# A change to a kernel

A Trainium2 kernel in raw Bass. Each change is traced through the code before it is run; then its result is given, and at the end why.

## The inputs

From the reference program:

~~~python
D_MODEL = 2048
BATCH = 1
SEQ = 256
DEPTH = 2
MIX_WIDTH = D_MODEL
SWA_WIDTH = MIX_WIDTH // 2
DN_WIDTH = MIX_WIDTH - SWA_WIDTH
HEAD_DIM = 64
N_Q_HEADS = SWA_WIDTH // HEAD_DIM
KV_GROUP = 8
N_KV_HEADS = N_Q_HEADS // KV_GROUP
WINDOW = 128
BLOCK = 128
ROPE_THETA = 10000.0
DN_HEAD_DIM = 128
DN_HEADS = DN_WIDTH // DN_HEAD_DIM
CONV_WIDTH = 4
CHUNK = 64
N_EXPERTS = 16
N_GROUPS = 4
EXPERTS_PER_GROUP = N_EXPERTS // N_GROUPS
TOP_K = 2
D_EXPERT = D_MODEL // 4
ALPHA = (2 * DEPTH) ** 0.25
BETA_INIT = (8 * DEPTH) ** -0.25
LN_EPS = 1e-5
RMS_EPS = 1e-6
SWA_KV_DIM = N_KV_HEADS * HEAD_DIM
DN_QKV_DIM = 3 * DN_WIDTH
PROJ_SIZES = (SWA_WIDTH, SWA_KV_DIM, SWA_KV_DIM, DN_QKV_DIM, DN_WIDTH, DN_HEADS, DN_HEADS)
PROJ_DIM = sum(PROJ_SIZES)
kernel_name = "hymba_swa_sink_gdn_grouped_moe_deepnorm"
_drawn_inputs = setup_inputs
def setup_inputs(seed: int = 0) -> dict:
    key = jax.random.key(seed)
    ks = jax.random.split(key, 20)
    f32 = jnp.float32
    def nrm(k, shape, scale):
        return jax.random.normal(k, shape, f32) * scale
    x = nrm(ks[0], (BATCH, SEQ, D_MODEL), 1.0)
    positions = jnp.broadcast_to(jnp.arange(SEQ, dtype=jnp.int32), (BATCH, SEQ))
    w_in = nrm(ks[1], (DEPTH, D_MODEL, PROJ_DIM), D_MODEL ** -0.5)
    attn_sinks = nrm(ks[2], (DEPTH, N_Q_HEADS), 0.5)
    conv_w = nrm(ks[3], (DEPTH, CONV_WIDTH, DN_QKV_DIM), CONV_WIDTH ** -0.5)
    a_log = jnp.log(jax.random.uniform(ks[4], (DEPTH, DN_HEADS), f32, 1.0, 16.0))
    dt = jnp.exp(jax.random.uniform(ks[5], (DEPTH, DN_HEADS), f32, math.log(1e-3), math.log(1e-1)))
    dt_bias = dt + jnp.log(-jnp.expm1(-dt))
    dn_norm_w = 1.0 + nrm(ks[6], (DEPTH, DN_HEAD_DIM), 0.02)
    w_out = nrm(ks[7], (DEPTH, MIX_WIDTH, D_MODEL), MIX_WIDTH ** -0.5 * BETA_INIT)
    ln1_g = 1.0 + nrm(ks[8], (DEPTH, D_MODEL), 0.02)
    ln1_b = nrm(ks[9], (DEPTH, D_MODEL), 0.02)
    router_w = nrm(ks[10], (D_MODEL, N_EXPERTS), D_MODEL ** -0.5)
    router_bias = nrm(ks[11], (N_EXPERTS,), 0.01)
    w_gate = nrm(ks[12], (DEPTH, N_EXPERTS, D_MODEL, D_EXPERT), D_MODEL ** -0.5)
    w_up = nrm(ks[13], (DEPTH, N_EXPERTS, D_MODEL, D_EXPERT), D_MODEL ** -0.5)
    w_down = nrm(ks[14], (DEPTH, N_EXPERTS, D_EXPERT, D_MODEL), D_EXPERT ** -0.5 * BETA_INIT)
    ln2_g = 1.0 + nrm(ks[15], (DEPTH, D_MODEL), 0.02)
    ln2_b = nrm(ks[16], (DEPTH, D_MODEL), 0.02)
    return {"x": x, "positions": positions, "w_in": w_in, "attn_sinks": attn_sinks,
            "conv_w": conv_w, "a_log": a_log, "dt_bias": dt_bias, "dn_norm_w": dn_norm_w,
            "w_out": w_out, "ln1_g": ln1_g, "ln1_b": ln1_b, "router_w": router_w,
            "router_bias": router_bias, "w_gate": w_gate, "w_up": w_up, "w_down": w_down,
            "ln2_g": ln2_g, "ln2_b": ln2_b}
def setup_inputs(seed=0):
    import zlib
    import numpy as np
    out = dict(_drawn_inputs(seed))
    spreads = {}
    factors = {'attn_sinks': 4.108, 'dn_norm_w': 3.969}
    for name, (base, spread) in spreads.items():
        noise = np.random.default_rng([zlib.crc32(name.encode()), seed]).standard_normal(out[name].shape)
        drawn = base * np.exp(spread * noise) if base else spread * noise
        out[name] = jnp.asarray(drawn.astype(out[name].dtype))
    for name, factor in factors.items():
        out[name] = (out[name] * factor).astype(out[name].dtype)
    return out
~~~

## The kernel

This version passes the check below. Parts that the changes do not touch are left out, as marked.

~~~python
from contextlib import ExitStack
import numpy as np
import concourse.bass as bass
from concourse import mybir
F32 = mybir.dt.float32
F32R = mybir.dt.float32r
I32 = mybir.dt.int32
ACT = mybir.ActivationFunctionType
ALU = mybir.AluOpType
AX = mybir.AxisListType
P = 128
WINDOW = 128
# ... lines 13 to 15 left out
RMS_EPS = 1e-6
N_GROUPS = 4
SLOTS = 64
# ... lines 19 to 22 left out
        self.sem, self.per = sem, per
    def at(self, turn, n):
        return turn * self.per + n
# ... lines 26 to 28 left out
    def do(self, ins):
        self.n += 1
        return ins.then_inc(self.counted.sem, 1)
    def sync(self):
        self.eng.wait_ge(self.counted.sem, self.counted.at(self.turn, self.n))
    def link(self, ins):
        self.do(ins)
        self.sync()
# ... lines 37 to 44 left out
def trunk(nc, x_in, positions, w_in, attn_sinks, conv_w, a_log, dt_bias, dn_norm_w, w_out, ln1_g, ln1_b,
# ... lines 46 to 49 left out
    KC = D // P
    n_q = attn_sinks.shape[1]
    q_dim = n_q * HEAD_DIM
    n_dn = a_log.shape[1]
    dk = dn_norm_w.shape[1]
    dn_dim = n_dn * dk
# ... lines 56 to 64 left out
    ALPHA = float((2 * depth) ** 0.25)
    HALF = n_dn // 2
    PANEL = 512
    PIECE = 4 * PANEL
    assert (T, NT, KC, HALF * P, FC) == (2 * P, 2, 16, PANEL, 4) and n_kv == 2 and dk == P
    off_kv = q_dim
    off_dn = q_dim + 2 * kv_dim
    off_z = off_dn + 3 * dn_dim
    off_ab = off_z + dn_dim
    assert 2 * n_dn == 16 and n_exp == 16
    IN_PANELS = [("q", 0), ("q", PANEL), ("kv", off_kv)]
    IN_PANELS += [("dn", off_dn + which * dn_dim + half * PANEL) for half in range(2) for which in range(3)]
    IN_PANELS += [("z", off_z), ("z", off_z + PANEL)]
    N_IN = len(IN_PANELS)
    N_OUT = D // PANEL
    MIX_PIECES = 4 * (N_IN + N_OUT)
    ORDER = [(i, j) for i in range(N_IN) for j in range(4)]
    ORDER += [(i, j) for i in (N_IN, N_IN + 1) for j in range(2)]
    ORDER += [(i, j) for j in (2, 3) for i in (N_IN, N_IN + 1)]
    ORDER += [(i, j) for i in (N_IN + 2, N_IN + 3) for j in range(4)]
    assert len(ORDER) == MIX_PIECES
# ... lines 86 to 91 stand in the diff
    PAIR_COUNTED = PAIR_PIECES - 2
    assert MIX_PIECES % RING == 0 and PAIR_PIECES == 2 * EXP_SLOTS
    MIX_USES = MIX_PIECES // RING
    LEVELS = P.bit_length() - 1
    N_FLAGS = 3 * n_exp
    AB_AT, TAPS_AT, COLS_AT = T, T + 64, T + 64 + 12 * n_dn
    assert COLS_AT + 2 * depth * KC <= PANEL
    ctx = ExitStack()
    with ctx:
        def sb(name, shape, dt=F32):
            return ctx.enter_context(nc.sbuf_tensor(name, shape, dt))
        def signal(name, per):
            return Signal(ctx.enter_context(nc.semaphore(name)), per)
        ring = sb("ring", [P, RING, PIECE])
        x_nat = sb("x_nat", [P, NT, D])
# ... lines 107 to 113 left out
        probs = region_a[:, 0:6144].rearrange("p (h k) -> p h k", h=n_q)
# ... lines 115 to 119 left out
        blocks = [slice(0, BLK), slice(BLK, P)]
# ... lines 121 to 133 left out
        qkv_t = region_b[:, :].rearrange("p (f w h t) -> p f w h t", f=2, w=3, h=HALF)
# ... lines 135 to 147 left out
        k_t = sb("k_t", [P, n_kv, T])
        v_rot = sb("v_rot", [P, 2 * PANEL])
        rot_a = v_rot[:, 0:PANEL]
        rot_b = v_rot[:, PANEL:2 * PANEL]
        conv_sq = sb("conv_sq", [P, 4 * PANEL])
        conv_y = conv_sq[:, 0:2 * PANEL].rearrange("p (a c) -> p a c", a=2)
        square = conv_sq[:, 2 * PANEL:].rearrange("p (a c) -> p a c", a=2)
        prob_t = sb("prob_t", [P, 4, 3 * P])
        prob_flat = prob_t[:, :, :].rearrange("p a c -> p (a c)")
        xg_half = [region_a[:, 6144:7168], prob_flat[:, 0:1024]]
        w_ab = prob_flat[:, 0:KC * 32].rearrange("p (k n) -> p k n", k=KC)
        ab_part = prob_flat[:, KC * 32:KC * 32 + T]
        logit_part = prob_flat[:, 0:2 * P].rearrange("p (t s) -> p t s", t=NT)
        pick2 = prob_flat[:, 1024:1024 + 2 * P].rearrange("p (t s) -> p t s", t=NT)
# ... lines 162 to 167 stand in the diff
        def state(h):
            return prob_t[:, 2 + h // 2, (h % 2) * P:(h % 2 + 1) * P]
        ident = sb("ident", [P, P])
        tri = sb("tri", [P, P])
        tri_strict = sb("tri_strict", [P, P])
        ones = sb("ones", [P, P])
        level_mask = sb("level_mask", [P, LEVELS - 1, BLK])
        pair_mask = sb("pair_mask", [P, BLK])
        ident_c = sb("ident_c", [P, BLK])
        level_full = region_a[:, 0:LEVELS * P].rearrange("p (v c) -> p v c", v=LEVELS)
        pair_full = region_a[:, LEVELS * P:(LEVELS + 1) * P]
        win_mask = sb("win_mask", [P, 3 * P])
        slot_id = sb("slot_id", [P, P])
        before = sb("before", [P, EPG, EPG])
        flag_exp = sb("flag_exp", [P, N_FLAGS])
        flag_off = sb("flag_off", [P, N_FLAGS])
        extra_id = sb("extra_id", [P, EXTRA])
        iota_i = sb("iota_i", [P, P], I32)
        inv_freq = sb("inv_freq", [P, HEAD_DIM // 2])
        cos_t = sb("cos_t", [P, NT, HEAD_DIM // 2])
        sin_t = sb("sin_t", [P, NT, HEAD_DIM // 2])
        ang = v_rot[:, 0:4 * NT * HEAD_DIM // 2].rearrange("p (a t f) -> p a t f", a=4, t=NT)
        pos_i = sb("pos_i", [P, NT], I32)
        pos_f = sb("pos_f", [P, NT])
# ... lines 192 to 197 stand in the diff
        b_rout = sb("b_rout", [P, n_exp])
        sinks = sb("sinks", [P, n_q])
        a_log_b = sb("a_log_b", [P, n_dn])
        dt_b = sb("dt_b", [P, n_dn])
        dn_w = sb("dn_w", [P, P])
        taps_nat = sb("taps_nat", [4 * 3 * n_dn, P])
        taps = sb("taps", [P, 4 * 3 * n_dn])
        mx = sb("mx", [P, NT, n_q])
        sink_e = sb("sink_e", [P, NT, n_q])
        row_sum = sb("row_sum", [P, NT, n_q])
        gates = sb("gates", [P, 10, NT, n_dn])
        g_nat = sb("g_nat", [P, NT, n_dn])
        beta = sb("beta", [P, NT, n_dn])
        gc = sb("gc", [P, 3, n_dn])
# ... lines 212 to 239 left out
        bank = [ctx.enter_context(nc.psum_tensor(f"bank{i}", [P, PANEL], F32)) for i in range(8)]
        consts = signal("consts", 0)
        pool_steps = signal("pool_steps", 0)
# ... lines 243 to 265 left out
        ab_act = signal("ab_act", 3)
        ab_dve = signal("ab_dve", 2)
        g_ready = signal("g_ready", 1)
        roped = signal("roped", 3)
        tq_done = signal("tq_done", 5)
        tq_read = signal("tq_read", 5)
        score_done = signal("score_done", n_q)
        score_read = signal("score_read", n_q)
        max_ready = signal("max_ready", 1)
        exp_done = signal("exp_done", 1)
        probs_ready = signal("probs_ready", 1)
        pt_done = signal("pt_done", n_q)
        pt_read = signal("pt_read", n_q)
        pv_done = signal("pv_done", n_q)
        pv_read = signal("pv_read", n_q // 2)
# ... lines 281 to 288 stand in the diff
        gc_act = signal("gc_act", 1)
        factors_ready = signal("factors_ready", 1)
        rows_ready = signal("rows_ready", 1)
        rows_turned = signal("rows_turned", 1)
        rows_read = signal("rows_read", 1)
        spread_done = signal("spread_done", 4)
        decay_arg = signal("decay_arg", 4)
        decay_exp = signal("decay_exp", 4)
        pair_done = signal("pair_done", 4)
        pair_read = signal("pair_read", 4)
        kv_done = signal("kv_done", 4)
        kv_read = signal("kv_read", 4)
        lt_done = signal("lt_done", 2 * LEVELS)
        masked_ready = signal("masked_ready", 2 * (LEVELS - 1))
        tlt_done = signal("tlt_done", 2 * (LEVELS - 1))
# ... lines 304 to 320 left out
        shift_ready = signal("shift_ready", 2)
        cols_loaded = signal("cols_loaded", 0)
        cols_read = signal("cols_read", 0)
        final_steps = signal("final_steps", 0)
        final_ready = signal("final_ready", 0)
        acc_ready = signal("acc_ready", 1)
        ln_done = signal("ln_done", 4)
        part_done = signal("part_done", 2)
        part_read = signal("part_read", 2)
        logit_done = signal("logit_done", 1)
        logit_exp = signal("logit_exp", 1)
        member_ready = signal("member_ready", 1)
        rank_done = signal("rank_done", 1)
        route_ready = signal("route_ready", 1)
        route_seen = signal("route_seen", 1)
# ... lines 336 to 342 stand in the diff
        gateup_done = signal("gateup_done", 2)
        scat_put = signal("scat_put", 8)
        scat_added = signal("scat_added", 8)
        scat_ready = signal("scat_ready", 1)
        silu_ready = signal("silu_ready", 1)
        hid_ready = signal("hid_ready", 1)
        hidt_done = signal("hidt_done", 1)
        hidt_read = signal("hidt_read", 1)
        down_done = signal("down_done", 4)
        hi_ready = signal("hi_ready", 4)
        y_ready = signal("y_ready", 4)
        stored = signal("stored", 0)
        w_in_v = w_in.rearrange("l (k p) n -> l p k n", p=P)
        w_out_v = w_out.rearrange("l (k p) n -> l p k n", p=P)
        w_gate_v = w_gate.rearrange("l e (p j k) f -> (l e) p j (k f)", p=P, k=4)
# ... lines 358 to 366 left out
        def _(pool):
# ... lines 368 to 374 left out
            for i in range(HEAD_DIM // 2):
                f = np.float32(1.0) / np.power(np.float32(ROPE_THETA), np.float32(2 * i / HEAD_DIM))
                s.do(pool.memset(inv_freq[:, i:i + 1], float(f)))
# ... lines 378 to 380 left out
            s.do(pool.memset(ones[:, :], 1.0))
            s.do(pool.memset(tri[:, :], 0.0))
            s.do(pool.memset(tri_strict[:, :], 0.0))
            s.do(pool.memset(level_full[:, :, :], 0.0))
            s.do(pool.memset(win_mask[:, :], -1e30))
            s.do(pool.memset(pair_full[:, :], 0.0))
            s.do(pool.memset(sum_groups[:, :], 0.0))
            s.do(pool.memset(sum_ab[:, :], 0.0))
            s.do(pool.memset(before[:, :, :], 0.0))
            s.do(pool.memset(flag_off[:, :], 0.0))
            s.do(pool.memset(gate_rows[:, :, :], 0.0))
            s.do(pool.memset(pairs_f[:, :], 0.0))
            s.do(pool.memset(slot_of[:, :, :], -1.0))
            s.do(pool.memset(gate_of[:, :, :], 0.0))
            s.do(pool.memset(zero[:, :], 0.0))
# ... lines 396 to 401 stand in the diff
            for a in range(4):
                select(sum_groups[:, :], ALU.not_equal, 1.0, -32 * a, [[-1, n_exp]])
                select(sum_ab[:, :], ALU.not_equal, 1.0, -32 * a - 16, [[-1, 2 * n_dn]])
            for j in (0, 2):
                own = win_mask[:, j * P:(j + 1) * P]
                s.link(pool.affine_select(out=own, in_=own, compare_op=ALU.is_gt, fill=0.0, base=0,
                                          pattern=[[1, P]], channel_multiplier=-1))
            select(win_mask[:, P:2 * P], ALU.is_ge, 0.0, 0, [[-1, P]])
            for lev in range(LEVELS - 1):
                b = 1 << lev
                m = level_full[:, lev, :].rearrange("p (n j i) -> p n j i", j=2, i=b)[:, :, 0, :]
                nb = P // (2 * b)
                s.link(pool.memset(m, -1.0))
                s.link(pool.affine_select(out=m, in_=m, compare_op=ALU.is_ge, fill=0.0, base=-b,
# ... lines 416 to 421 left out
            for rows in blocks:
                s.do(pool.tensor_copy(level_mask[rows, :, :], level_full[rows, 0:LEVELS - 1, rows]))
                s.do(pool.tensor_copy(pair_mask[rows, :], pair_full[rows, rows]))
                s.do(pool.tensor_copy(ident_c[rows, :], ident[rows, rows]))
# ... lines 426 to 428 left out
            for tau in range(3):
                s.do(pool.memset(flag_off[:, tau * n_exp:(tau + 1) * n_exp], float(SLOTS * (tau + 1))))
# ... lines 431 to 437 left out
        def _(sp):
# ... lines 439 to 475 left out
            for l in range(depth):
# ... lines 477 to 479 left out
                def row(a):
                    return a[bass.ds(l, 1)].rearrange("a n -> (a n)").partition_broadcast(P)
                for n, (i, j) in enumerate(ORDER):
# ... lines 483 to 491 left out
                    if (i, j) == (0, 3):
# ... lines 493 to 502 left out
                        for dst, src in ((sinks, attn_sinks), (a_log_b, a_log), (dt_b, dt_bias), (dn_w, dn_norm_w)):
                            sp.dma_start(dst[:, :], row(src)).then_inc(small_loaded.sem, 16)
                    if (i, j) == (N_IN + 2, 0):
                        sp.wait_ge(to_done.sem, to_done.at(l, 4))
                        sp.dma_start(ln_par[:, 0, :], row(ln1_g)).then_inc(ln1_loaded.sem, 16)
                        sp.dma_start(ln_par[:, 1, :], row(ln1_b)).then_inc(ln1_loaded.sem, 16)
# ... lines 509 to 522 left out
                sp.dma_start(ln_par[:, 0, :], row(ln2_g)).then_inc(affine_loaded.sem, 16)
                sp.dma_start(ln_par[:, 1, :], row(ln2_b)).then_inc(affine_loaded.sem, 16)
            for t in range(NT):
                for side in range(2):
                    cols = slice(side * D // 2, (side + 1) * D // 2)
# ... lines 528 to 531 left out
        def _(pe):
# ... lines 533 to 540 left out
            for l in range(depth):
# ... lines 542 to 551 left out
                def k_step(i, k, tiles=(0, 1)):
# ... lines 553 to 617 left out
                def panel(i, first=0, end=KC):
                    for k in range(first, end):
                        k_step(i, k)
                for t in range(NT):
                    for k in range(KC):
# ... lines 623 to 625 left out
                        k_step(0, k, (t,))
# ... lines 627 to 629 left out
                panel(1)
                panel(2)
# ... lines 632 to 637 left out
                for g in range(4):
# ... lines 639 to 652 left out
                    if g == 3:
                        panel(3, 0, 2)
# ... lines 655 to 657 left out
                panel(3, 2, 4)
# ... lines 659 to 661 left out
                    .then_inc(tq_done.sem, 1)
                panel(3, 4)
                pe.wait_ge(tq_read.sem, tq_read.at(l, 5))
                pe.wait_ge(ab_dve.sem, ab_dve.at(l, 2))
                for h in range(0, n_q, 2):
                    kv = h // (n_q // n_kv)
                    if h >= 4:
                        pe.wait_ge(score_read.sem, score_read.at(l, h - 2))
                    pair = [(bank[4 + (h + r) % 4], slice(r * HEAD_DIM, (r + 1) * HEAD_DIM)) for r in range(2)]
                    for b, rows in pair:
                        pe.matmul(b[:, 0:P], q_t[rows, h // 2, 0:P], k_t[rows, kv, 0:P], start=True, stop=True)
                    for b, rows in pair:
                        pe.matmul(b[:, P:3 * P], q_t[rows, h // 2, P:T], k_t[rows, kv, :], start=True, stop=True)\
                            .then_inc(score_done.sem, 1)
# ... lines 676 to 691 stand in the diff
                owing = list(range(4, KC))
                for i in range(n_q // 2 + 1):
                    for h in (2 * i, 2 * i + 1) if 2 * i < n_q else ():
                        if h >= 2:
                            pe.wait_ge(pt_read.sem, pt_read.at(l, h - 1))
                        for j in range(3):
                            m = pe.transpose(bank[4 + h % 2][:, j * P:(j + 1) * P],
                                             probs[:, h, j * P:(j + 1) * P], ident[:, :])
                        m.then_inc(pt_done.sem, 1)
                    if i:
                        hh = 2 * i - 2
                        kv = hh // (n_q // n_kv)
                        vs = slice(kv * HEAD_DIM, (kv + 1) * HEAD_DIM)
                        pe.wait_ge(pt_read.sem, pt_read.at(l, hh + 2))
                        if hh >= 4:
                            pe.wait_ge(pv_read.sem, pv_read.at(l, hh // 2 - 1))
                        pair = [(bank[6 + hh // 2 % 2][r * HEAD_DIM:(r + 1) * HEAD_DIM, 0:T], prob_t[:, (hh + r) % 4, :])
                                for r in range(2)]
                        for o, pt in pair:
                            pe.matmul(o[:, 0:P], v_nat[:, 0, vs], pt[:, 0:P], start=True, stop=True)
                        for o, pt in pair:
                            pe.matmul(o[:, P:T], v_nat[:, 0, vs], pt[:, P:2 * P], start=True, stop=False)
                        for o, pt in pair:
                            pe.matmul(o[:, P:T], v_nat[:, 1, vs], pt[:, 2 * P:3 * P], start=False, stop=True)\
                                .then_inc(pv_done.sem, 1)
                    for _ in range(2 if i < 3 else 1):
# ... lines 718 to 728 stand in the diff
                pe.matmul(bank[4][:, 2 * n_dn:3 * n_dn], ones[:, :], g_nat[:, 0, :], start=True, stop=True)\
                    .then_inc(gc_done.sem, 1)
                panel(8)
# ... lines 732 to 740 stand in the diff
                def meanwhile(n):
                    for _ in range(min(n, len(left))):
                        i, k, t = left.pop(0)
                        k_step(i, k, (t,))
                last_quarters = [(i, k) for i in (11, 12) for k in range(12, KC)]
                def turn_out(half):
                    for t in range(NT):
                        n = 2 * half + t
                        if n == 1:
                            meanwhile(5)
                        if n == 3:
                            meanwhile(len(left))
                            for i, k in last_quarters[:-1]:
                                k_step(i, k, (0,))
                        pe.wait_ge(dn_out.sem, dn_out.at(l, n + 1))
                        transposes(0, lambda j: o_nat[:, t, (half * HALF + j) * P:(half * HALF + j + 1) * P],
                                   bank[4 + t]).then_inc(to_done.sem, 1)
                for half in range(2):
                    q_h, k_h, v_h = (qkv_t[:, half, w] for w in range(3))
                    pe.wait_ge(normed.sem, normed.at(l, 4 * half + 4))
                    pe.wait_ge(silu_done.sem, silu_done.at(l, 6 * half + 6))
                    for t in range(NT):
                        n = 2 * half + t
# ... lines 764 to 770 stand in the diff
                            meanwhile(1)
                            pe.wait_ge(o_ready.sem, o_ready.at(l, 1))
                            pe.wait_ge(to_read.sem, to_read.at(l, 2))
                        for kind in range(2):
                            for hh in range(2):
                                at = ((kind * NT + t) * 2 + half) * 2 + hh
                                for row_of in range(2):
                                    lo = 64 * row_of
                                    m = pe.matmul(bank[4 + row_of][:, kind * T + hh * P:kind * T + (hh + 1) * P],
                                                  ident[lo:lo + 16, lo + at:lo + at + 1].to_broadcast([16, P]),
                                                  gate_rows_t[lo:lo + 16, :], start=True, stop=True)
                        m.then_inc(spread_done.sem, 1)
                        for h in range(HALF):
                            pe.matmul(bank[6][:, h * P:(h + 1) * P], k_h[:, h, tok], k_h[:, h, tok],
                                      start=True, stop=True)
# ... lines 786 to 797 left out
                    def in_quarters(out_of, lhs_of, rhs_of):
                        for h in range(HALF):
                            for swap in range(2):
                                for t in range(NT):
                                    rows = blocks[(t + swap) % 2]
                                    m = pe.matmul(out_of(t, h)[rows, :], lhs_of(t, h, rows), rhs_of(t, h, rows),
                                                  start=True, stop=True)
                        return m
                    def off(h, of=0):
                        return slice(of + h * BLK, of + (h + 1) * BLK)
                    for lev in range(LEVELS - 1):
# ... lines 809 to 811 left out
                        in_quarters(lambda t, h: bank[4 + 2 * t][:, off(h)],
                                    lambda t, h, rows: l_t[rows, t, h, rows],
                                    lambda t, h, rows: inv_c[rows, t, h, :] if lev else ident[rows, rows])\
                            .then_inc(lt_done.sem, 1)
                        meanwhile(1 if lev else 2)
                        if lev:
                            pe.wait_ge(masked_ready.sem, masked_ready.at(l, n_tlt + lev))
                            pe.sem_inc(blocks_seen.sem, 1)
                            in_quarters(lambda t, h: bank[5 + 2 * t][:, off(h)],
                                        lambda t, h, rows: invt_c[rows, t, h, :],
                                        lambda t, h, rows: masked[rows, t, h, :])
                            in_quarters(lambda t, h: bank[5 + 2 * t][:, off(h, T)],
                                        lambda t, h, rows: masked[rows, t, h, :],
                                        lambda t, h, rows: invt_c[rows, t, h, :]).then_inc(tlt_done.sem, 1)
# ... lines 826 to 873 left out
                for i, k in last_quarters:
                    if (i, k) == (12, 12):
                        k_step(12, KC - 1, (0,))
                    k_step(i, k, (1,))
                panel(13)
# ... lines 879 to 906 left out
                pe.matmul(bank[5][:, n_exp:2 * n_exp], ones[:, :], member[:, 0, :], start=False, stop=True)
                pe.matmul(bank[5][:, 2 * n_exp:3 * n_exp], ones[:, :], member[:, 0, :], start=True, stop=False)
                pe.matmul(bank[5][:, 2 * n_exp:3 * n_exp], ones[:, :], member[:, 1, :], start=False, stop=True)\
# ... lines 910 to 932 left out
                def pair_turn(q, last):
# ... lines 934 to 938 left out
                    for w in range(2):
                        for j in range(4):
# ... lines 941 to 945 left out
                            for kk in range(4):
                                k = 4 * j + kk
                                for e in range(2):
                                    rows = slice(e * SLOTS, (e + 1) * SLOTS)
                                    m = pe.matmul(bank[2 + w][rows, :],
                                                  xg_half[k // 8][:, k % 8 * P + rows.start:k % 8 * P + rows.stop],
# ... lines 952 to 973 left out
                    for f in range(FC):
# ... lines 975 to 977 left out
                        for c in DOWN_ORDER:
                            if f == 0:
                                pe.wait_ge(scat_added.sem, scat_added.at(q + l, c + 1 if c else 7))
                            for e in range(2):
                                rows = slice(e * SLOTS, (e + 1) * SLOTS)
                                m = pe.matmul(bank[4 + c][rows, :], hid_t[:, f, rows],
# ... lines 984 to 1003 left out
        def _(act):
            act.wait_ge(consts.sem, 1)
            def take_x(layer, t):
                for g in (4 * t, 4 * t + 1):
# ... lines 1008 to 1012 left out
                    else:
                        for j in range(4):
                            c = g % 4 * 4 + j
                            m = act.activation(xT[:, c, t * P:(t + 1) * P], src[:, j * P:(j + 1) * P], ACT.Identity,
                                               scale=ln2_cols[:, 0, layer - 1, c:c + 1],
                                               bias=ln2_cols[:, 1, layer - 1, c:c + 1])
# ... lines 1019 to 1024 left out
            for l in range(depth):
# ... lines 1026 to 1039 left out
                act.activation(gates[:, 1], gates[:, 0], ACT.Exp, scale=-1.0).then_inc(ab_act.sem, 1)
                s.do(act.activation(gates[:, 7, 0], a_log_b[:, :], ACT.Exp))
                act.activation(gates[:, 8], gates[:, 9], ACT.Exp, scale=-1.0).then_inc(ab_act.sem, 1)
                act.wait_ge(ab_dve.sem, ab_dve.at(l, 2))
                act.activation(gates[:, 3], gates[:, 2], ACT.Ln).then_inc(ab_act.sem, 1)
                for g in range(4):
                    t, c = g // 2, 4 * (g % 2)
                    act.wait_ge(tq_done.sem, tq_done.at(l, g + 1))
                    act.activation(q_t[:, c:c + 4, t * P:(t + 1) * P],
                                   bank[5 + g % 3][:, :].rearrange("p (c t) -> p c t", c=4), ACT.Copy)\
                        .then_inc(tq_read.sem, 1)
                act.wait_ge(tq_done.sem, tq_done.at(l, 5))
                act.activation(k_t[:, :, :].rearrange("p v t -> p (v t)"), bank[6][:, :], ACT.Copy)\
                    .then_inc(tq_read.sem, 1)
                def silu(n):
                    p, b = n // 2, n % 2
                    half, w = p // 3, p % 3
                    act.wait_ge(conv_ready.sem, conv_ready.at(l, n + 1))
                    act.activation(qkv_t[:, half, w, 2 * b:2 * b + 2, :].rearrange("p h t -> p (h t)"),
# ... lines 1059 to 1083 stand in the diff
                for h in range(n_q):
                    act.activation(probs[:, h, 0:P], probs[:, h, 0:P], ACT.Exp, bias=mx[:, 0, h:h + 1],
                                   accum_out=row_sum[:, 0, h:h + 1])
                    act.activation(probs[:, h, P:3 * P], probs[:, h, P:3 * P], ACT.Exp, bias=mx[:, 1, h:h + 1],
                                   accum_out=row_sum[:, 1, h:h + 1])
                act.activation(sink_e[:, :, :], sink_e[:, :, :], ACT.Exp).then_inc(exp_done.sem, 1)
                for n in range(2, 6):
                    silu(n)
                for h in range(n_q):
                    act.wait_ge(pt_done.sem, pt_done.at(l, h + 1))
                    if h >= 4:
                        act.wait_ge(pv_done.sem, pv_done.at(l, h - 3))
                    act.activation(prob_t[:, h % 4, :], bank[4 + h % 2][:, 0:3 * P], ACT.Copy)\
                        .then_inc(pt_read.sem, 1)
                norms(0)
# ... lines 1099 to 1102 left out
                act.wait_ge(gc_dve.sem, gc_dve.at(l, 1))
                act.activation(gfac[:, 0:2, :], gfac[:, 0:2, :], ACT.Exp).then_inc(gc_act.sem, 1)
                act.wait_ge(rows_turned.sem, rows_turned.at(l, 1))
                act.activation(gate_rows_t[:, :], bank[7][:, 0:P], ACT.Copy).then_inc(rows_read.sem, 1)
# ... lines 1107 to 1115 left out
                def rms_root(half, t):
                    act.wait_ge(rms_arg.sem, rms_arg.at(l, 2 * half + t + 1))
                    act.activation(rms[:, 1], rms[:, 0], ACT.Sqrt, bias=eps_dn[:, 1:2], scale=1.0 / dk)\
# ... lines 1119 to 1147 left out
                for t in range(NT):
                    act.wait_ge(var_ready.sem, var_ready.at(l, t + 1))
                    act.activation(ln_s[:, 0, t:t + 1], mean_var[:, t, 1:2], ACT.Sqrt, bias=eps_dn[:, 2:3])\
# ... lines 1151 to 1160 left out
                act.activation(r[:, 0].rearrange("p t e -> p (t e)"), bank[5][:, 64:64 + NT * n_exp],
                               ACT.Exp, scale=-1.0)\
# ... lines 1163 to 1167 left out
                for t in range(NT):
                    m = act.activation(acc[:, t, :].rearrange("p (q c) -> p q c", c=KC),
                                       x_nat[:, t, :].rearrange("p (c q) -> p q c", c=KC), ACT.Copy, scale=ALPHA)
# ... lines 1171 to 1180 left out
                def pair_turn(q, last):
# ... lines 1182 to 1187 left out
                    for e in range(2):
                        rows = slice(e * SLOTS, (e + 1) * SLOTS)
                        act.activation(slot_gate[rows, :], bank[0][rows, NT * P + e:NT * P + e + 1], ACT.Copy)
                    act.activation(scat_rows[:, :], bank[0][:, 0:NT * P], ACT.Copy).then_inc(scat_ready.sem, 1)
                    act.wait_ge(scat_ready.sem, q + (l + 2))
                    for n, c in enumerate(DOWN_ORDER):
                        act.wait_ge(down_done.sem, q * 4 + (n + 1))
                        act.activation(y_hi[:, c * PANEL:(c + 1) * PANEL], bank[4 + c][:, :], ACT.Copy,
                                       scale=slot_gate[:, 0:1]).then_inc(hi_ready.sem, 1)
# ... lines 1197 to 1203 left out
                for t in range(NT):
                    act.wait_ge(var_ready.sem, var_ready.at(l, 2 + t + 1))
                    act.activation(ln_s[:, 0, t:t + 1], mean_var[:, t, 1:2], ACT.Sqrt, bias=eps_dn[:, 2:3])\
                        .then_inc(ln_sqrt.sem, 1)
                    act.wait_ge(shift_ready.sem, shift_ready.at(l, t + 1))
                    for side in range(2):
                        cols = slice(side * D // 2, (side + 1) * D // 2)
                        act.activation(x_nat[:, t, cols], acc[:, t, cols], ACT.Identity, scale=ln_s[:, 1, t:t + 1],
                                       bias=ln_s[:, 2, t:t + 1]).then_inc(layer_open.sem, 1)
# ... lines 1213 to 1216 left out
        def _(dve):
# ... lines 1218 to 1235 left out
            for l in range(depth):
                s = Steps(dve, dve_steps, l)
# ... lines 1238 to 1242 left out
                if l == 0:
# ... lines 1244 to 1250 left out
                    for j, shift in ((1, 0.0), (2, 0.25)):
# ... lines 1252 to 1257 left out
                        if j == 2:
                            once.link(ts(ang[:, j], ang[:, j], float(np.pi / 2), None, ALU.add))
# ... lines 1260 to 1273 left out
                def rope(ps, t, heads, out_ap):
                    v = ps.rearrange("p (h r d) -> p h r d", h=heads, r=2)
                    n = heads * HEAD_DIM
                    a = rot_a[:, 0:n].rearrange("p (h d) -> p h d", h=2 * heads)
                    b = rot_b[:, 0:n].rearrange("p (h d) -> p h d", h=2 * heads)
# ... lines 1279 to 1282 left out
                    a2 = rot_a[:, 0:n].rearrange("p (h r d) -> p h r d", h=heads, r=2)
                    b2 = rot_b[:, 0:n].rearrange("p (h r d) -> p h r d", h=heads, r=2)
# ... lines 1285 to 1329 left out
                s.do(dve.reciprocal(beta[:, :, :], gates[:, 8]))
# ... lines 1331 to 1334 left out
                s.do(dve.reciprocal(gates[:, 2], gates[:, 2]))
# ... lines 1336 to 1340 left out
                def conv(p):
                    half, w = p // 3, p % 3
                    i = 3 + p
                    for b in range(2):
# ... lines 1345 to 1350 left out
                        for tap in range(4):
                            back = 3 - tap
                            for c in range(2):
                                w_c = taps[:, tap * 3 * n_dn + chunk + c:tap * 3 * n_dn + chunk + c + 1]
                                o = conv_y[:, n % 2, c * T:(c + 1) * T]
                                src = ps[:, c * T:(c + 1) * T]
                                if tap == 0:
                                    w_c = taps[:, 3 * 3 * n_dn + chunk + c:3 * 3 * n_dn + chunk + c + 1]
                                    s.do(ts(o, src, w_c, None, ALU.mult))
                                else:
                                    back = tap
                                    w_c = taps[:, (3 - tap) * 3 * n_dn + chunk + c:(3 - tap) * 3 * n_dn + chunk + c + 1]
                                    s.do(stt(out=o[:, back:T], in0=src[:, 0:T - back], scalar=w_c,
                                             in1=o[:, back:T], op0=ALU.mult, op1=ALU.add))
                            s.sync()
# ... lines 1366 to 1379 stand in the diff
                    stt(out=probs[:, h, :], in0=bank[4 + h % 4][:, 0:3 * P], scalar=HEAD_DIM ** -0.5,
                        in1=win_mask[:, :], op0=ALU.mult, op1=ALU.add).then_inc(score_read.sem, 1)
                dve.wait_ge(score_read.sem, score_read.at(l, n_q))
                s.do(dve.tensor_reduce(mx[:, 0, :], probs[:, :, 0:P], AX.X, ALU.max))
                s.do(dve.tensor_reduce(mx[:, 1, :], probs[:, :, P:3 * P], AX.X, ALU.max))
                s.sync()
                s.link(tt(mx[:, :, :], mx[:, :, :], bc(sinks[:, :], 1, NT), ALU.max))
                s.do(tt(sink_e[:, :, :], bc(sinks[:, :], 1, NT), mx[:, :, :], ALU.subtract))
                ts(mx[:, :, :], mx[:, :, :], -1.0, None, ALU.mult).then_inc(max_ready.sem, 1)
                conv(1)
                dve.wait_ge(exp_done.sem, exp_done.at(l, 1))
                s.link(tt(row_sum[:, :, :], row_sum[:, :, :], sink_e[:, :, :], ALU.add))
                s.link(dve.reciprocal(row_sum[:, :, :], row_sum[:, :, :]))
                s.do(tt(probs[:, :, 0:P], probs[:, :, 0:P], bc(row_sum[:, 0, :], 2, P), ALU.mult))
                tt(probs[:, :, P:3 * P], probs[:, :, P:3 * P], bc(row_sum[:, 1, :], 2, 2 * P), ALU.mult)\
                    .then_inc(probs_ready.sem, 1)
                conv(2)
                for j in range(n_q // 2):
                    dve.wait_ge(pv_done.sem, pv_done.at(l, 2 * j + 2))
                    dve.tensor_copy(mixT[:, j, :], bank[6 + j % 2][:, 0:T]).then_inc(pv_read.sem, 1)
# ... lines 1400 to 1405 left out
                tt(gfac[:, 0, :], gc[:, 2, :], gc[:, 0, :], ALU.subtract).then_inc(gc_dve.sem, 1)
# ... lines 1407 to 1421 left out
                for half in range(2):
                    if half == 0:
                        dve.wait_ge(pt_done.sem, pt_done.at(l, n_q))
# ... lines 1425 to 1457 left out
                    for t in range(NT):
                        for rows in blocks:
                            s.do(tt(invt_c[rows, t], l_t[rows, t, :, rows], bc(pair_mask[rows, :], 1, HALF), ALU.mult))
# ... lines 1461 to 1470 left out
                    for lev in range(1, LEVELS - 1):
# ... lines 1472 to 1479 left out
                        for t in range(NT):
# ... lines 1481 to 1483 left out
                            else:
                                for rows in blocks:
                                    s.do(tt(inv_t[rows, t, :, rows], delta[rows], invt_c[rows, t], ALU.add))
# ... lines 1487 to 1500 left out
                    def head_norm(t):
# ... lines 1502 to 1506 left out
                        s.link(dve.reciprocal(rms[:, 2], rms[:, 1]))
# ... lines 1508 to 1531 left out
                def layer_norm(t):
# ... lines 1533 to 1537 left out
                    s.link(dve.reciprocal(ln_s[:, 1, t:t + 1], ln_s[:, 0, t:t + 1]))
                    for side in range(2):
                        cols = slice(side * D // 2, (side + 1) * D // 2)
                        half = slice(side * KC // 2, (side + 1) * KC // 2)
# ... lines 1542 to 1565 left out
                s.link(dve.reciprocal(r[:, 0], r[:, 0]))
# ... lines 1567 to 1589 left out
                s.link(dve.reciprocal(gr[:, 0, :, 1], gr[:, 0, :, 0]))
# ... lines 1591 to 1620 left out
                s.link(ts(pair_n[:, :], n_pairs_f, float(n_exp // 2), None, ALU.add))
                s.link(ts(ext[:, 2, 0:1], n_pairs_f, pairs_f[:, 0:1], float(n_exp // 2), ALU.add, ALU.add))
# ... lines 1623 to 1654 left out
                def pair_turn(pair, q):
# ... lines 1656 to 1660 left out
                    for n, c in enumerate(DOWN_ORDER):
                        dve.wait_ge(hi_ready.sem, q * 4 + (n + 1))
                        cols = slice(c * PANEL, (c + 1) * PANEL)
# ... lines 1664 to 1668 left out
                def shift(t):
                    dve.wait_ge(ln_sqrt.sem, ln_sqrt.at(l, 2 + t + 1))
                    s.link(dve.reciprocal(ln_s[:, 1, t:t + 1], ln_s[:, 0, t:t + 1]))
# ... lines 1672 to 1690 left out
            for t in range(NT):
# ... lines 1692 to 1694 left out
                for side in range(2):
                    cols = slice(side * D // 2, (side + 1) * D // 2)
# ... lines 1697 to 1715 left out
~~~

## The check

Each version is built for the chip and then run in the instruction-level simulator with its race detector on. The run must end, and the outputs must be finite and agree with the reference within bounds. A version can fail by a data race, a semaphore race, a deadlock, NaN or inf, wrong values, a read of memory that it has not written, or a refusal by the build. The simulator fills memory that was never written with NaN and refuses most reads of bytes that still belong to an earlier tile.

## Change 1, to the kernel above

~~~diff
--- before.py
+++ after.py
@@ -86,6 +86,7 @@
     SCATTER_BANKS = [4, 5, 6, 7, 1, 3, 4, 1]
     GATHER_BANKS = [2, 3, 0, 1]
     DOWN_ORDER = [1, 2, 3, 0]
+    NORM_BANKS = [4, 6, 7, 5]
     XT_BANKS = [[0, 2, 5, 6, 1, 3, 4, 7], [2, 3, 6, 7, 0, 1, 2, 3]]
     EXP_SLOTS = 2 * RING
     PAIR_PIECES = 24
@@ -162,6 +163,8 @@
         v_beta = v_rot[:, :].rearrange("p (t h c) -> p t h c", t=NT, h=HALF)
         k_in = conv_y[:, 0, :].rearrange("p (h c) -> p h c", h=HALF)
         k_out = conv_y[:, 1, :].rearrange("p (h c) -> p h c", h=HALF)
+        squares = [square[:, 0, :], square[:, 1, :], rot_a, rot_b]
+        norm_rows = square[:, 0, :]
         v_new = square[:, :, :].rearrange("p t (h c) -> p t h c", h=HALF)
         def w_t(h):
             return prob_t[:, h // 2, (h % 2) * P:(h % 2 + 1) * P]
@@ -192,6 +195,8 @@
         zero = sb("zero", [P, 1])
         exp_zero = sb("exp_zero", [P, 1])
         eps_dn = sb("eps_dn", [P, 3])
+        norm_scale = sb("norm_scale", [P, 1])
+        norm_eps = sb("norm_eps", [P, 1])
         w_rout = sb("w_rout", [P, KC, 32])
         sum_groups = sb("sum_groups", [P, n_exp])
         sum_ab = sb("sum_ab", [P, 2 * n_dn])
@@ -281,8 +286,10 @@
         conv_ready = signal("conv_ready", 12)
         silu_done = signal("silu_done", 12)
         square_ready = signal("square_ready", 8)
-        ss_done = signal("ss_done", 8)
-        norm_sqrt = signal("norm_sqrt", 8)
+        ss_done = signal("ss_done", 2)
+        norm_sqrt = signal("norm_sqrt", 2)
+        norm_inverted = signal("norm_inverted", 2)
+        norm_spread = signal("norm_spread", 8)
         normed = signal("normed", 8)
         gc_done = signal("gc_done", 1)
         gc_dve = signal("gc_dve", 1)
@@ -336,7 +343,7 @@
         open_seen = signal("open_seen", 1)
         moe_open = signal("moe_open", 1)
         act_steps = signal("act_steps", 5)
-        dve_steps = signal("dve_steps", 366)
+        dve_steps = signal("dve_steps", 358)
         gather_done = signal("gather_done", 4)
         gather_read = signal("gather_read", 4)
         pick2_ready = signal("pick2_ready", 1)
@@ -396,6 +403,9 @@
             s.do(pool.memset(eps_dn[:, 0:1], float(dk * RMS_EPS)))
             s.do(pool.memset(eps_dn[:, 1:2], RMS_EPS))
             s.do(pool.memset(eps_dn[:, 2:3], LN_EPS))
+            for rows, scale in ((slice(0, P // 2), float(dk)), (slice(P // 2, P), 1.0)):
+                s.do(pool.memset(norm_scale[rows, :], scale))
+                s.do(pool.memset(norm_eps[rows, :], scale * RMS_EPS))
             s.sync()
             select(tri[:, :], ALU.is_gt, 1.0, 0, [[-1, P]])
             select(tri_strict[:, :], ALU.is_ge, 1.0, 0, [[-1, P]])
@@ -676,16 +686,24 @@
                     k_step(4, h)
                     k_step(4, h + 1)
                 panel(5)
-                def square_sums(half, i, k):
+                def square_sums(half):
+                    pe.wait_ge(square_ready.sem, square_ready.at(l, 4 * half + 4))
+                    if half:
+                        pe.wait_ge(normed.sem, normed.at(l, 4))
                     for u in range(4):
-                        n = 4 * half + u
-                        if u:
-                            k_step(i, k + u - 1)
-                        pe.wait_ge(square_ready.sem, square_ready.at(l, n + 1))
-                        if u >= 2:
-                            pe.wait_ge(norm_sqrt.sem, norm_sqrt.at(l, n - 1))
-                        pe.matmul(bank[4 + u % 2][:, :], ones[:, :], square[:, n % 2, :], start=True, stop=True)\
-                            .then_inc(ss_done.sem, 1)
+                        m = pe.matmul(bank[5][32 * u:32 * u + 32, :], ones[:, 0:32], squares[u], start=True, stop=True)
+                    m.then_inc(ss_done.sem, 1)
+                def spread_norms(half):
+                    pe.wait_ge(norm_inverted.sem, norm_inverted.at(l, half + 1))
+                    if half == 0:
+                        pe.wait_ge(pv_read.sem, pv_read.at(l, n_q // 2))
+                    else:
+                        pe.wait_ge(gc_dve.sem, gc_dve.at(l, 1))
+                        pe.wait_ge(rows_read.sem, rows_read.at(l, 1))
+                    for u in range(4):
+                        row = slice(32 * u, 32 * u + 1)
+                        pe.matmul(bank[NORM_BANKS[u]][:, :], ones[row, :], norm_rows[row, :], start=True, stop=True)\
+                            .then_inc(norm_spread.sem, 1)
                 pe.wait_ge(score_read.sem, score_read.at(l, n_q))
                 panel(6, 0, 4)
                 pe.wait_ge(probs_ready.sem, probs_ready.at(l, 1))
@@ -718,11 +736,13 @@
                         k_step(6, owing.pop(0))
                 assert not owing
                 pe.wait_ge(pt_read.sem, pt_read.at(l, n_q))
-                panel(7, 0, 2)
-                square_sums(0, 7, 2)
-                panel(7, 5)
+                panel(7, 0, 3)
+                square_sums(0)
+                panel(7, 3, 10)
+                spread_norms(0)
+                panel(7, 10)
                 pe.wait_ge(g_ready.sem, g_ready.at(l, 1))
-                pe.wait_ge(norm_sqrt.sem, norm_sqrt.at(l, 4))
+                pe.wait_ge(normed.sem, normed.at(l, 4))
                 pe.wait_ge(pv_read.sem, pv_read.at(l, n_q // 2))
                 for t in range(NT):
                     pe.matmul(bank[4][:, t * n_dn:(t + 1) * n_dn], tri[:, :], g_nat[:, t, :], start=True, stop=True)
@@ -732,9 +752,11 @@
                 pe.wait_ge(rows_ready.sem, rows_ready.at(l, 1))
                 pe.transpose(bank[7][:, 0:P], gate_rows[:, :, :].rearrange("p r i -> p (r i)"), ident[:, :])\
                     .then_inc(rows_turned.sem, 1)
-                panel(9, 0, 6)
-                square_sums(1, 9, 6)
-                panel(9, 9)
+                panel(9, 0, 7)
+                square_sums(1)
+                panel(9, 7, 11)
+                spread_norms(1)
+                panel(9, 11)
                 left = [(10, k, t) for k in range(KC) for t in range(NT)]
                 left += [(i, k, t) for i in (11, 12) for k in range(8) for t in range(NT)]
                 left += [(i, k, t) for i in (11, 12) for k in range(8, 12) for t in range(NT)]
@@ -764,7 +786,7 @@
                         tok = slice(t * P, (t + 1) * P)
                         if n == 0:
                             pe.wait_ge(rows_read.sem, rows_read.at(l, 1))
-                            pe.wait_ge(norm_sqrt.sem, norm_sqrt.at(l, 8))
+                            pe.wait_ge(normed.sem, normed.at(l, 8))
                         if t == 1 or half == 1:
                             pe.wait_ge(kv_read.sem, kv_read.at(l, n))
                         if t == 0 and half == 1:
@@ -1059,25 +1081,14 @@
                                    conv_y[:, n % 2, :], ACT.Silu).then_inc(silu_done.sem, 1)
                 def norms(half):
                     act.wait_ge(silu_done.sem, silu_done.at(l, 6 * half + 6))
-                    for u in range(6):
-                        n = 4 * half + u
-                        if u < 4:
-                            w, b = u // 2, u % 2
-                            if n >= 2:
-                                act.wait_ge(ss_done.sem, ss_done.at(l, n - 1))
-                            act.activation(square[:, n % 2, :],
-                                           qkv_t[:, half, w, 2 * b:2 * b + 2, :].rearrange("p h t -> p (h t)"),
-                                           ACT.Square).then_inc(square_ready.sem, 1)
-                        if u >= 2:
-                            n = 4 * half + u - 2
-                            w = (u - 2) // 2
-                            act.wait_ge(ss_done.sem, ss_done.at(l, n + 1))
-                            if n >= 2:
-                                act.wait_ge(normed.sem, normed.at(l, n - 1))
-                            act.activation(rot_ab[n % 2], bank[4 + n % 2][:, :], ACT.Sqrt,
-                                           bias=eps_dn[:, w:w + 1], scale=float(dk) if w == 0 else 1.0)\
-                                .then_inc(norm_sqrt.sem, 1)
-                rot_ab = [rot_a[:, :], rot_b[:, :]]
+                    if half:
+                        act.wait_ge(normed.sem, normed.at(l, 4))
+                    for u in range(4):
+                        act.activation(squares[u], qkv_t[:, half, u // 2, u % 2 * 2:u % 2 * 2 + 2, :]
+                                       .rearrange("p h t -> p (h t)"), ACT.Square).then_inc(square_ready.sem, 1)
+                    act.wait_ge(ss_done.sem, ss_done.at(l, half + 1))
+                    act.activation(norm_rows, bank[5][:, :], ACT.Sqrt, bias=norm_eps[:, 0:1], scale=norm_scale[:, 0:1])\
+                        .then_inc(norm_sqrt.sem, 1)
                 silu(0)
                 silu(1)
                 act.wait_ge(max_ready.sem, max_ready.at(l, 1))
@@ -1366,14 +1377,13 @@
                         dve.sem_inc(conv_ready.sem, 1)
                     dve.sem_inc(proj_read.sem, 1)
                 def normalise(half):
+                    dve.wait_ge(norm_sqrt.sem, norm_sqrt.at(l, half + 1))
+                    dve.reciprocal(norm_rows, norm_rows).then_inc(norm_inverted.sem, 1)
                     for u in range(4):
-                        n = 4 * half + u
                         w, b = u // 2, u % 2
-                        dve.wait_ge(norm_sqrt.sem, norm_sqrt.at(l, n + 1))
-                        ra = (rot_a, rot_b)[n % 2]
-                        s.link(dve.reciprocal(ra[:, :], ra[:, :]))
+                        dve.wait_ge(norm_spread.sem, norm_spread.at(l, 4 * half + u + 1))
                         v = qkv_t[:, half, w, 2 * b:2 * b + 2, :].rearrange("p h t -> p (h t)")
-                        tt(v, v, ra[:, :], ALU.mult).then_inc(normed.sem, 1)
+                        tt(v, v, bank[NORM_BANKS[u]][:, :], ALU.mult).then_inc(normed.sem, 1)
                 conv(0)
                 for h in range(n_q):
                     dve.wait_ge(score_done.sem, score_done.at(l, h + 1))
~~~

### Trace

1. The hunks, in order.
- `NORM_BANKS = [4, 6, 7, 5]`: PSUM banks for the spread norms.
- `squares` is the two halves of `square` plus `rot_a`, `rot_b`; `norm_rows` aliases `square[:, 0, :]`.
- New `[P, 1]` tensors `norm_scale`, `norm_eps`.
- `ss_done` and `norm_sqrt` go from 8 to 2 per layer; `norm_inverted` (2) and `norm_spread` (8) are new.
- `dve_steps` 366 to 358.
- Pool memsets of the two new tensors, by partition half.
- PE: `square_sums` writes four quadrants of bank 5; `spread_norms` writes banks 4, 6, 7, 5.
- PE call sites are re-split; two `norm_sqrt` waits become `normed` waits.
- ACT `norms`: four Squares, one Sqrt.
- DVE `normalise`: one reciprocal, four multiplies from PSUM.

2. Counts per layer. `square_ready`: 4 per half, 8. `ss_done`, `norm_sqrt`, `norm_inverted`: one per half, 2 each. `norm_spread`, `normed`: 8 each. The removed `s.link(dve.reciprocal(...))` ran 4 × 2 = 8 times, and 366 − 8 = 358 matches.
K-steps: `panel(7, 0, 3)`, `(7, 3, 10)`, `(7, 10)` cover 0 to 15; `panel(9, 0, 7)`, `(9, 7, 11)`, `(9, 11)` likewise. The old helper supplied 2, 3, 4 and 6, 7, 8, and these are now inside the ranges.

3. Values. u = 0, 1 are q (w = 0) and land on partitions 0–63, with scale `dk` and bias `dk * RMS_EPS`. u = 2, 3 are k on 64–127, with scale 1.0 and bias `RMS_EPS`. The old code had `eps_dn[:, w:w + 1]` and `float(dk) if w == 0 else 1.0`, the same numbers. All four quadrants × 512 columns of bank 5 are written before the Sqrt reads it whole. Row `32 * u` of `norm_rows` times a row of ones broadcasts norm u to 128 partitions. The memsets precede `s.sync()` on Pool, and ACT starts with `act.wait_ge(consts.sem, 1)`.

4. Legality of `square_sums`. The stationary operand is `ones[:, 0:32]`, K = 128, M = 32; outputs start at partitions 0, 32, 64, 96. The Trainium skill, "TensorE: Matmul & The Clock Gate", allows tile positions at 0/32/64/96 with the output's start partition as column tile; it also notes a hardware bug on the fourth bus quadrant, so partition 96 keeps some doubt. Each `start=True` clears only its own quadrant, and nothing accumulates. One increment on the last matmul suffices, as that page has matmuls ending in program order. In `spread_norms` both operands start at `32 * u` with K = 1, and each row tile has its own bank. The DVE multiply has one PSUM input.

5. Do the Squares of half 0 overwrite live bytes? `rot_a`/`rot_b` were last used by `rope` and `ang`; ACT has waited on `silu_done` 6, which follows later DVE `conv` work. The old code wrote the same tensors from the same ACT function. `v_nat` is defined in lines left out. For half 1, `act.wait_ge(normed.sem, normed.at(l, 4))` implies `norm_spread` 4, so all four spread matmuls have finished reading `norm_rows`, and the earlier sums have finished reading `squares`.

6. `norm_rows` chain. The Sqrt overwrites `squares[0]` after `ss_done`, which covers the matmul reading it and, through `square_ready` 4, the Square that wrote it. Reciprocal waits on `norm_sqrt`; PE waits on `norm_inverted`. Closed at each link.

7. Bank 5 for `square_sums(0)`. Its last reader is the ACT copy for h = 15, and `pe.wait_ge(pt_read.sem, pt_read.at(l, n_q))` precedes. For half 1 the last reader is the multiply u = 3, covered by `normed.at(l, 4)`. The spread into bank 5 (u = 3) follows the Sqrt read through `norm_sqrt` then `norm_inverted`.

8. `spread_norms(0)`, banks 4, 6, 7. Bank 4 was read for h = 14, under the same `pt_read` wait. Banks 6 and 7 are read by the `mixT` copies j = 6, 7, under `pv_read.at(l, 8)`. The gc matmuls into bank 4 follow `normed.at(l, 4)`, as does the transpose into bank 7.

9. `spread_norms(1)`. Bank 7 is read by the `gate_rows_t` copy, covered by `rows_read` 1. Bank 4 holds the gc sums; the instruction raising `gc_dve` reads `gc[:, 2, :]` and `gc[:, 0, :]`, SBUF results. Is that subtract ordered after the reads of bank 4 that fill `gc`? It needs them complete for its own inputs, and the filling lines 1400–1405 are left out. Bank 6 was last read by multiply u = 1 of half 0, under `normed` 4. After the spread, banks 4 to 7 are next written at n = 0, behind `normed.at(l, 8)`.

10. Is there a wait cycle in half 0? PE `square_sums(0)` needs ACT's four Squares, which come after the 16 `prob_t` copies; those need only PE work already issued. `spread_norms(0)` needs the reciprocal and `pv_read` 8. `normalise(0)` cannot precede the `mixT` copies: printed DVE order is `conv(2)`, then the copies, with no call between, so the call is in lines 1400–1421. PE now waits for `normed` 4 before raising `gc_done`. If `normalise(0)` stood after DVE's wait on `gc_done`, that is a cycle. The old PE waited on `norm_sqrt` 4 at that point, and the old Sqrt for n = 2 waited on `normed` 1, n = 3 on `normed` 2, so `normalise(0)` already ran before `gc_done` was consumed. That removes the gc cycle.

11. Panel banks against `conv`. PE runs `panel(7, 3, 10)` before `spread_norms(0)` and `panel(7, 10)` after it. Panel 6 finished in the `owing` loop; `conv(4)` needs panel 7 complete. The old code had three k-steps of panel 7 inside `square_sums(0)` with `panel(7, 5)` after the wait on `norm_sqrt` n − 1 = 1, 2. Those Sqrts had no `normed` wait at n = 0, 1, so the old PE could finish panel 7 without `normalise(0)`. The new PE cannot. If DVE ran `conv(4)` before `normalise(0)`, DVE would wait on panel 7 while PE waits on `norm_inverted` 1. By step 10 `normalise(0)` lies within lines 1400–1405, before the `gc_dve` subtract; six lines hold it, the `gc_done` wait and the copies of `gc`, leaving little room. The deciding lines are left out.

12. Half 1. PE at `spread_norms(1)` has panels 6, 7, 8 complete, so `conv(3..5)` and `silu_done` 12 do not depend on it. `gc_dve` and `rows_read` depend on PE work issued before `panel(9, 0, 7)`. ACT's copy raising `rows_read` stands after `norms(0)`; the `norms(1)` call is in lines left out, and even ahead of the copy it needs, beside `silu_done` 12 and `normed` 4, only `ss_done` 2, which PE gives before the `rows_read` wait. A DVE or ACT read of panel 9 placed before `normalise(1)` or `norms(1)` would block on `panel(9, 11)`; those lines are not printed. The old PE also needed all four Squares before `panel(9, 9)`, which settles the ACT side.

13. Later users of the aliases. `v_new` (over `square`) and `v_beta` (over `v_rot`) are written after `normed` 8 is reached on the path through PE, which covers the last reads. DVE's reciprocal and the following multiply touch different tensors. The removed ACT waits on `ss_done` and `normed` guarded slot reuse that now occurs once per half, handled in step 5.

14. Weighing. No printed line gives a certain fault. Open risks: a build refusal of the tiles at partition 96 or of a pointer `scale` with Sqrt, and a cycle through unprinted DVE order. The riskiest new access is the overwrite of bank 4 in `spread_norms(1)`, closed by `pe.wait_ge(gc_dve.sem, gc_dve.at(l, 1))`. The version is expected to pass.

Verdict before the run: it passes the check (chance of passing: 70 in 100).

### Result

The version failed with a data race.

~~~text
RaceCondition: Serialization hazard (Pool instruction with Q7 core 4 writing SBUF partitions 64-79 then Pool instruction with Q7 core 0 writing SBUF partitions 64-79): the earlier instruction is Pool instruction #59 and engine Pool is only synchronized with Pool instructions through #41 when the current instruction issues; two Q7 cores both reading, or both writing, the same 16 SBUF partitions at the same time can corrupt data and hang the Pool engine (seen on trn2 hardware). Make the Pool engine wait for the earlier instruction's completion before it issues the current one.
Earlier instruction:
I-113 :  PL Memset out=[dt.float32@eps_dn_set+2:[[3, 128], [1, 1]]] mode=Const constant=925353388  update:S[pool_steps]++1
Current instruction:
I-116 :  PL Memset out=[dt.float32@norm_scale_set+64:[[1, 64], [1, 1]]] mode=Const constant=1065353216  update:S[pool_steps]++1
~~~

## Trying a fix

The message pairs two Pool memsets. #59 (I-113) is `pool.memset(eps_dn[:, 2:3], LN_EPS)`: it spans 128 partitions, so core 4 writes 64-79. I-116 is the change's second-pass memset of `norm_scale[rows, :]` to 1.0. Cores are counted from the operand's start partition, so with `slice(P // 2, P)` core 0 writes 64-79. Pool has waited only through #41, and the new loop has no wait before the existing `s.sync()`. The different tensors do not help, because the hazard belongs to the partitions. The upper `norm_eps` memset has the same fault. A repair that keeps these memsets in this order must complete all full-width memsets before either upper-half memset. `s.sync()` at the loop head does that for both; the existing one separates them from the selects. The printed `for rows in blocks` copies passed before and stay as they are.

~~~diff
--- before.py
+++ after.py
@@ -405,4 +405,5 @@
             s.do(pool.memset(eps_dn[:, 2:3], LN_EPS))
             for rows, scale in ((slice(0, P // 2), float(dk)), (slice(P // 2, P), 1.0)):
+                s.sync()
                 s.do(pool.memset(norm_scale[rows, :], scale))
                 s.do(pool.memset(norm_eps[rows, :], scale * RMS_EPS))
~~~

The second pass now waits for every counted Pool step, so core 0 cannot write 64-79 beside core 4. The two upper memsets use one mapping of cores. `s.sync()` adds no increment and waits only on work already issued, so counts and memory totals stay. The fault stopped the check before the PE, ACT and DVE parts were judged: a cycle through the unprinted place of `normalise`, or an early overwrite by the four Squares, may still show. Passing is somewhat likelier than failing. Chance of passing: 66 in 100.

The patched version passed the check.

The run confirms that the fault is gone and that none was hidden behind it in this check; the patched version was not run on a chip. The patch cures the hazard by real completion waits on Pool and keeps the whole change. It orders slightly more than needed: either trip's `s.sync()` would put a wait between the full-width memsets and the upper-half ones. It gives up some overlap among Pool's setup memsets.

## Why change 1 failed

The rule comes from the message: two Q7 cores must not both write, or both read, the same 16 partitions unordered. The pair it reports shows that this holds even in different tensors. The Trainium skill, "GPSIMD Engine Reference", agrees that consecutive Pool instructions are no barrier between cores. Before the change, the `eps_dn` memsets just before `s.sync()` all spanned 128 partitions, so each partition kept its core. Whether the two cores meet on a chip depends on timing, and the failing version was not run on one.

The trace in hindsight. Step 3 stopped short: "The memsets precede `s.sync()` on Pool, and ACT starts with `act.wait_ge(consts.sem, 1)`." Both halves are true, but on Pool they order the memsets only against what comes later, the selects, and `consts` reaches 1 before these memsets, so that wait does not cover them for ACT. No step looked at their neighbours on Pool. The skill's warning about Q7 cores was reason to ask which core serves the slice that starts at `P // 2`.

Step 14's "No printed line gives a certain fault" was therefore false, and its choice of the bank 4 overwrite as the riskiest new access missed the Pool loop. The counts of step 2 hold (366 − 8 = 358). The code behind the open risks, tiles at partition 96, the pointer `scale` and a cycle through DVE's order, is unchanged in the patched version, which was built and passed in the simulator, so none of them came true in this check.

To carry over. The Q7 cores of a Pool compute instruction are counted from its operand's start partition. When a change puts two Pool instructions near each other and different cores would both write, or both read, the same 16 partitions, check that Pool waits for the earlier one's completion before it issues the later one, even if the tensors differ. Here the start partitions were 0 and 64.
